# A change to a kernel

A Trainium2 kernel in raw Bass. Each change is traced through the code before it is run; then its result is given, and at the end why.

## The inputs

From the reference program:

~~~python
D_MODEL = 1024
BATCH = 1
SEQ = 1024
DEPTH = 1
CHUNK = 64
Q_BLOCK = 2 * CHUNK
N_META = 16
HEAD_DIM = 64
MIX_WIDTH = D_MODEL
ATTN_WIDTH = MIX_WIDTH // 2
CONV_WIDTH = MIX_WIDTH - ATTN_WIDTH
N_ATTN_HEADS = ATTN_WIDTH // HEAD_DIM
N_MIX_GROUPS = MIX_WIDTH // HEAD_DIM
CONV_K = 3
SPLIT_SIZES = (ATTN_WIDTH, ATTN_WIDTH, ATTN_WIDTH, N_ATTN_HEADS, CONV_WIDTH, CONV_WIDTH, CONV_WIDTH)
IN_WIDTH = sum(SPLIT_SIZES)
N_GROUPS = 4
EXPERTS_PER_GROUP = 8
N_EXPERTS = N_GROUPS * EXPERTS_PER_GROUP
TOP_K = 2
D_EXPERT = D_MODEL // 2
MOE_BLOCK = 128
EPS = 1e-6
kernel_name = "hymba_fox_shortconv_hmoe_block"
_drawn_inputs = setup_inputs
def setup_inputs(seed: int = 0) -> dict:
    key = jax.random.key(seed)
    ks = jax.random.split(key, 20)
    f32 = jnp.float32
    nrm = lambda k, shape, scale: jax.random.normal(k, shape, f32) * scale
    return {
        'x': nrm(ks[0], (BATCH, SEQ, D_MODEL), 1.0),
        'meta_tokens': nrm(ks[1], (N_META, D_MODEL), 1.0),
        'attn_norm': 1.0 + nrm(ks[2], (DEPTH, D_MODEL), 0.02),
        'w_in': nrm(ks[3], (DEPTH, D_MODEL, IN_WIDTH), D_MODEL ** -0.5),
        'b_forget': jax.random.uniform(ks[4], (DEPTH, N_ATTN_HEADS), f32, 1.0, 4.0),
        'conv_w': nrm(ks[5], (DEPTH, CONV_K, CONV_WIDTH), CONV_K ** -0.5),
        'mix_norm': 1.0 + nrm(ks[6], (DEPTH, MIX_WIDTH), 0.02),
        'w_out': nrm(ks[7], (DEPTH, MIX_WIDTH, D_MODEL), MIX_WIDTH ** -0.5),
        'ffn_norm': 1.0 + nrm(ks[8], (DEPTH, D_MODEL), 0.02),
        'w_router_group': nrm(ks[9], (DEPTH, D_MODEL, N_GROUPS), D_MODEL ** -0.5),
        'b_router_group': nrm(ks[10], (DEPTH, N_GROUPS), 0.01),
        'w_router_expert': nrm(ks[11], (DEPTH, D_MODEL, N_EXPERTS), D_MODEL ** -0.5),
        'b_router_expert': nrm(ks[12], (DEPTH, N_EXPERTS), 0.01),
        'w_gate': nrm(ks[13], (DEPTH, N_EXPERTS, D_MODEL, D_EXPERT), D_MODEL ** -0.5),
        'w_up': nrm(ks[14], (DEPTH, N_EXPERTS, D_MODEL, D_EXPERT), D_MODEL ** -0.5),
        'w_down': nrm(ks[15], (DEPTH, N_EXPERTS, D_EXPERT, D_MODEL), D_EXPERT ** -0.5),
        'final_norm': 1.0 + nrm(ks[16], (D_MODEL,), 0.02),
    }
def setup_inputs(seed=0):
    import zlib
    import numpy as np
    out = dict(_drawn_inputs(seed))
    spreads = {}
    factors = {'ffn_norm': 3.03, 'b_router_group': 6.559, 'b_router_expert': 6.368, 'final_norm': 2.858}
    for name, (base, spread) in spreads.items():
        noise = np.random.default_rng([zlib.crc32(name.encode()), seed]).standard_normal(out[name].shape)
        drawn = base * np.exp(spread * noise) if base else spread * noise
        out[name] = __import__('jax').numpy.asarray(drawn.astype(out[name].dtype))
    for name, factor in factors.items():
        out[name] = (out[name] * factor).astype(out[name].dtype)
    return out
~~~

## The kernel

This version passes the check below. Parts that the changes do not touch are left out, as marked.

~~~python
import concourse.bass as bass
from concourse import mybir
from contextlib import ExitStack
F32 = mybir.dt.float32
F32R = mybir.dt.float32r
BF16 = mybir.dt.bfloat16
I32 = mybir.dt.int32
ACT = mybir.ActivationFunctionType
ALU = mybir.AluOpType
AX = mybir.AxisListType
P = 128
SEQ, META, D = 1024, 16, 1024
L = SEQ + META
NT = SEQ // P
KD = D // P
# ... lines 16 to 23 left out
BLK = 96
OVB = 2 * SEQ // BLK // 2 * 2 + 2
NBLK = NE + OVB
UNITS, UNIT = 6, 2048
NB_LESS = SEQ // BLK
BANK = 512
CH = 348
LP = 3 * CH
CHUNKS = [(b * CH, CH) for b in range(3)]
# ... lines 33 to 44 left out
def wait_apart(eng, sem, value, passed):
    eng.wait_ge(sem, value)
    eng.sem_inc(passed, 1)
class Core:
    def __init__(self, nc, ctx):
        self.nc, self.ctx, self.scope, self.spent = nc, ctx, ctx, []
# ... lines 51 to 57 left out
    def ps(self, ctx, name, shape, dt=F32):
        return ctx.enter_context(self.nc.psum_tensor(name, shape, dt))
def constants(c, nc, begin):
    made = c.sem("const_made")
    steps = [
        (c.ident, 0.0), (c.maskneg, 0.0), (c.blkavg, 0.0), (c.tri, 1.0), (c.ones_bf, 1.0), (c.ident_bf, 0.0)]
    with nc.Block() as block:
# ... lines 65 to 81 left out
        def _(dve):
            dve.wait_ge(made, len(steps))
            nc.vector.memset(c.blkavg[0:HD, 0:HD], 1.0 / HD)
            nc.vector.memset(c.blkavg[HD:P, HD:P], 1.0 / HD)
            nc.vector.memset(c.eps[:], EPS)
def three_passes(nc, out, xh, xl, wh, wl, first, last):
    nc.tensor.matmul(out, xh, wh, start=first, stop=False)
    nc.tensor.matmul(out, xh, wl, start=False, stop=False)
    return nc.tensor.matmul(out, xl, wh, start=False, stop=last)
PASSES = 3 * KD
def project(nc, c, outs, wh, wl, cols, m=P, a=0, b=PASSES):
    for n_pass in range(a, b):
        k = n_pass // 3
        w, z = ((wh, c.zh), (wh, c.zl), (wl, c.zh))[n_pass % 3]
# ... lines 96 to 101 stand in the diff
    if i % 2:
        if len(groups[-1]) <= 2:
            groups[-1].append("meta")
        else:
            groups.append(["meta"])
    return groups
def mixers(c, nc, x, meta_tokens, attn_norm, w_in, b_forget, conv_w, mix_norm):
    GR = [tile_groups(i) for i in range(NT)] * 2
    STEPS = 2 * NT
    before = [sum(len(g) for g in GR[:s]) for s in range(STEPS + 1)]
# ... lines 112 to 116 left out
    WT = 6
    NEXT = WT
    cuts = [(0, 8, 12, 16, 20, PASSES)] + [(0, 5, 10, 15, 20, PASSES)] * 2
    filler = {5 * t + a: (3 + t, cuts[t][a], cuts[t][a + 1]) for t in range(3) for a in range(5)}
    filler.update({STEPS - 1: (NEXT, 0, 7), STEPS: (NEXT, 7, 16), STEPS + 1: (NEXT, 16, PASSES)})
    with ExitStack() as ctx:
        raw = [c.sb(ctx, f"a_raw{s}", [P, KD, P], F32) for s in range(2)]
        wh = [c.sb(ctx, f"a_wh{t}", [P, KD, P], F32R) for t in range(2)]
        wl = [c.sb(ctx, f"a_wl{t}", [P, KD, P], F32R) for t in range(2)]
        qs = c.sb(ctx, "a_qs", [P, 2, SEQ], F32R)
# ... lines 127 to 134 left out
        tp = [c.sb(ctx, f"a_tp{s}", [P, L], F32) for s in range(2)]
        meta_probs = c.sb(ctx, "a_meta_probs", [P, META], F32)
# ... lines 137 to 140 left out
        den = c.sb(ctx, "a_den", [P, STEPS], F32)
        rden = c.sb(ctx, "a_rden", [P, STEPS], F32)
        taps = c.sb(ctx, "v_taps", [P, TAPS * FT], F32)
        u = c.sb(ctx, "v_u", [P, LP], F32)
        cv = c.sb(ctx, "v_cv", [P, LP], F32)
        f_w, f_wh, f_wl = (c.sb(ctx, "f_" + n, [P, KD, HEADS], dt) for n, dt in (("w", F32), ("wh", F32R), ("wl", F32R)))
        f_bias = c.sb(ctx, "f_bias", [HEADS, 1], F32)
        f_y, f_mag, f_soft, f_log, f_cum, f_one = (b[0:HEADS, 0:L] for b in (u, cv, tp[0], o, tp[1], cb))
        F = {n: c.sem("f_" + n) for n in ("w_in", "w_hi", "w_lo", "multiplied", "y_done", "mag_done", "exp_done",
# ... lines 150 to 161 stand in the diff
        rows = [META] + [P] * NT
        starts = [0] + [META + t * P for t in range(NT)]
        xt = [c.mx[:, s, :] for s in range(3)]
        zt = [c.mx[:, 3 + s, :] for s in range(3)]
        gain = c.mx[:, 6, :]
        ss, ms, rs = (c.sb(ctx, "n_" + n, [P, PIECES], F32) for n in ("ss", "ms", "rs"))
        ring = [pt[:], po[:], pj[:, 2 * BANK:3 * BANK]]
        N = {n: c.sem("n_" + n) for n in ("gain_in", "squared", "logged", "rooted", "scaled", "turned", "hi", "lo", "mixg_in")}
        x_in = [c.sem(f"n_x_in{s}") for s in range(3)]
# ... lines 171 to 173 left out
        def load_first_weights(sp, t):
            col = (Q0, K0)[t]
            sp.dma_start(raw[t][:], w_in[0, :, col:col + P].rearrange("(k p) n -> p k n", p=P)).then_inc(raw_in[t], 16)
# ... lines 177 to 184 left out
        def banks(ps):
            return [ps[:, b * BANK:b * BANK + CH] for b in range(3)]
        def turned_half(n, h):
            return ring[(2 * n + h) % 3].rearrange("p (k t) -> p k t", t=P)[:, :, 0:rows[n]]
        def in_chunks(sb):
            return sb.rearrange("p (b n) -> p b n", n=CH)
        def by_chunk(ps):
            return ps.rearrange("p (b n) -> p b n", n=BANK)[:, :, 0:CH]
        halves = [pj[:, 0:BANK], pj[:, BANK:2 * BANK]]
        q_cols = [(META, BANK), (META + BANK, BANK)]
        OUTS = [halves, banks(s3), banks(pj), banks(pj), banks(pj), halves, halves]
        COLS = [q_cols, CHUNKS, CHUNKS, CHUNKS, CHUNKS, q_cols, q_cols]
# ... lines 197 to 199 left out
        def width(i):
            return META + P * (i + 1)
        def sides(final):
            cuts = (0, BANK, SEQ) if final else (0, SEQ)
            return list(enumerate(zip(cuts, cuts[1:])))
        with nc.Block() as block:
            @block.sync
            def _(sp):
                def load(i, t):
                    sp.wait_ge(S["split_lo"], i * WT + (t + 1))
                    col = (Q0, K0, V0, X0, C0, B0, Q0 + P, K0 + P)[t]
                    sp.dma_start(raw[t % 2][:], w_in[0, :, bass.ds(i * P + col, P)].rearrange("(k p) n -> p k n", p=P)
# ... lines 212 to 228 left out
                def pair(i, final):
                    def bias(h):
# ... lines 231 to 234 left out
                    bias(0)
                    for t in range(3, WT):
                        load(i, t)
                    bias(1)
                    for t in range(WT, WT + 2):
# ... lines 240 to 245 left out
            def _(pool):
                pool.wait_ge(S["blanks_made"], 7)
                rows = [c.xrows[r:r + HD, :] for r in range(0, (NE + 2) * BLK, HD)] + [c.yrows[r:r + HD, :] for r in range(NE * BLK, NBLK * BLK, HD)]
                for n, to in enumerate(rows):
                    if n % 5 == 0:
                        pool.wait_ge(S["projected"], 4 + n // 5)
                    pool.dma_start(to, kl[lower, 1, 0:D].bitcast(F32)).then_inc(c.rows_blanked, 16)
                pool.wait_ge(c.rows_blanked, 16 * len(rows))
            @block.scalar
            def _(act):
                nc.scalar.preload_act_table_set(LN_AND_EXP)
                nc.scalar.activation(ident_r[:], c.ident[:], ACT.Copy).then_inc(S["masks_made"], 1)
                nc.scalar.activation(mask_r[:], c.maskneg[:], ACT.Copy).then_inc(S["masks_made"], 1)
                def split_high(i, t):
                    act.wait_ge(raw_in[t % 2], i * (16 * WT // 2) + 16 * (t // 2 + 1))
                    act.wait_ge(S["projected"], i * WT + (t + 1))
                    nc.scalar.activation(wh[t % 2][:], raw[t % 2][:], ACT.Copy).then_inc(S["split_hi"], 1)
                def root(n):
# ... lines 264 to 270 left out
                    nc.scalar.activation(ms[0:m, at], ss[0:m, at], ACT.Ln, scale=1.0 / D, bias=c.eps[0:m, 0:1]
# ... lines 272 to 274 left out
                def turned_high(n):
                    for h in range(2):
                        act.wait_ge(N["turned"], 2 * n + h + 1)
                        nc.scalar.activation(c.zh[:, 4 * h:4 * h + 4, starts[n]:starts[n] + rows[n]],
                                             turned_half(n, h), ACT.Copy).then_inc(N["hi"], 1)
# ... lines 280 to 282 left out
                nc.scalar.activation(f_wh[:], f_w[:], ACT.Copy).then_inc(F["w_hi"], 1)
# ... lines 284 to 296 left out
                nc.scalar.activation(f_soft, f_mag, ACT.Ln, bias=1.0).then_inc(F["soft_done"], 1)
                def pair(i, final):
                    def split(t):
                        split_high(i, t)
                    def projected(t):
                        act.wait_ge(S["projected"], i * WT + (t + 3))
                    def softmax(s):
                        w = width(s % NT)
                        act.wait_ge(S["topped"], i * STEPS + (STEPS + s + 1))
                        nc.scalar.activation(tp[s % 2][:, 0:w], tp[s % 2][:, 0:w], ACT.Exp, bias=ntop[:, s:s + 1],
                                             accum_out=den[:, s:s + 1]).then_inc(S["probs"], 1)
                    projected(0)
                    nc.scalar.activation(qs[lower, 0, :], pj[lower, 0:SEQ], ACT.Copy, scale=HD ** -0.5)
                    nc.scalar.activation(qs[upper, 1, :], pj[upper, 0:SEQ], ACT.Copy, scale=HD ** -0.5).then_inc(S["q_hi"], 1)
                    split(2)
                    projected(1)
                    for h in range(2):
                        for to in (own_half[h], other_half[h]):
# ... lines 315 to 323 stand in the diff
                        f = own_half[h]
                        nc.scalar.activation(v2[:, 0:NT, h, f], vt[:, :, f], ACT.Copy)
                        last = nc.scalar.activation(v2[0:META, NT, h, f], s3[0:META, 2 * BANK + f.start:2 * BANK + f.stop],
                                                    ACT.Copy)
                    last.then_inc(S["v_hi"], 1)
                    split(4)
                    for s in range(STEPS + 2):
                        if s == 5:
                            projected(3)
                            nc.scalar.activation(in_chunks(cv[:]), by_chunk(pj[:]), ACT.Copy).then_inc(S["x_copied"], 1)
                            split(5)
                        if s >= 3 and s % 2 == 1:
# ... lines 336 to 338 left out
                            nc.scalar.activation(half[g % 2][own_half[h], :],
                                                 po[other_half[h], 0:2 * P],
                                                 ACT.Copy).then_inc(S["half_copied"], 1)
                        if s == 0:
                            softmax(0)
                        if 1 <= s <= STEPS:
# ... lines 345 to 347 left out
                            for a, group in enumerate(GR[r]):
                                n = before[r] + a
                                act.wait_ge(S["turned"], i * NGR + (n + 1))
                                cols = slice((r % 2) * P, (r % 2) * P + P)
                                tiles = [kt for kt in group if kt != "meta"]
                                if tiles:
                                    ins = nc.scalar.activation(
                                        pth[:, tiles[0]:tiles[-1] + 1, cols],
                                        pt[:, 0:len(tiles) * P].rearrange("p (t q) -> p t q", q=P), ACT.Copy)
                                if "meta" in group:
                                    at = len(tiles) * P
                                    ins = nc.scalar.activation(pth[0:META, NT, :], pt[0:META, at:at + 2 * P], ACT.Copy)
# ... lines 360 to 362 left out
                        if s == 10 and not final:
                            split(NEXT)
                        if s == STEPS - 1:
                            act.wait_ge(S["gated"], i + 1)
                            nc.scalar.activation(u[:, 0:SEQ], cv[:, 0:SEQ], ACT.Square).then_inc(S["c_squared"], 1)
                            if not final:
                                split(NEXT + 1)
                        if s == STEPS:
                            act.wait_ge(S["c_averaged"], i + 1)
                            nc.scalar.activation(u[:, 0:SEQ], s3[:, 0:SEQ], ACT.Ln, bias=c.eps[:, 0:1]).then_inc(S["c_ln"], 1)
                            act.wait_ge(S["c_ln"], i + 1)
                            nc.scalar.activation(u[:, 0:SEQ], u[:, 0:SEQ], ACT.Exp, scale=-0.5).then_inc(S["c_rooted"], 1)
                    for n, (a, b) in sides(final):
                        act.wait_ge(S["o_scaled"], i + (n + 1))
# ... lines 377 to 383 stand in the diff
                    pair(i, False)
                pair(PAIRS - 1, True)
            @block.vector
            def _(dve):
                chain = Chain(dve, S["own"])
                link = chain.link
                dve.sem_inc(S["split_lo"], 2)
                dve.sem_inc(S["topped"], STEPS)
                dve.sem_inc(S["o_added"], 1)
                def split_low(i, t):
                    dve.wait_ge(S["split_hi"], i * WT + (t + 1))
                    nc.vector.tensor_tensor(wl[t % 2][:], raw[t % 2][:], wh[t % 2][:].bitcast(F32),
                                            ALU.subtract).then_inc(S["split_lo"], 1)
                for blank in (kl[lower, 1, :], kl[upper, 0, :], v2[:, NT, :, :], pth[:, NT, :], ptl[:, NT, :]):
                    nc.vector.memset(blank.bitcast(F32), 0.0).then_inc(S["blanks_made"], 1)
                link(nc.vector.memset(f_one, 1.0))
                nc.vector.memset(c.zh[:, :, L:LP].bitcast(F32), 0.0).then_inc(S["blanks_made"], 1)
                nc.vector.memset(c.zl[:, :, L:LP].bitcast(F32), 0.0).then_inc(S["blanks_made"], 1)
# ... lines 402 to 427 left out
                for b, (at, n) in enumerate((at, min(n, L - at)) for at, n in CHUNKS):
                    last = nc.vector.tensor_scalar(f_y[:, at:at + n], s3[0:HEADS, b * BANK:b * BANK + n], f_bias[:, 0:1],
# ... lines 430 to 437 left out
                dve.wait_ge(S["blanks_made"], 7)
# ... lines 439 to 441 left out
                def pair(i, final):
                    def split(t):
                        split_low(i, t)
                    dve.wait_ge(S["q_hi"], i + 1)
                    nc.vector.scalar_tensor_tensor(out=qs[upper, 0, :], in0=pj[lower, 0:SEQ], scalar=HD ** -0.5,
                                                   in1=qs[lower, 0, :].bitcast(F32), op0=ALU.mult, op1=ALU.subtract)
                    nc.vector.scalar_tensor_tensor(out=qs[lower, 1, :], in0=pj[upper, 0:SEQ], scalar=HD ** -0.5,
                                                   in1=qs[upper, 1, :].bitcast(F32), op0=ALU.mult,
                                                   op1=ALU.subtract).then_inc(S["q_lo"], 1)
                    split(2)
                    dve.wait_ge(S["k_hi"], i + 1)
                    for h in range(2):
                        f = own_half[h]
                        last = nc.vector.tensor_tensor(in_chunks(kl[f, h, :]), by_chunk(s3[f, :]),
                                                       in_chunks(kh[f, h, :]).bitcast(F32), ALU.subtract)
                    last.then_inc(S["k_lo"], 1)
                    split(3)
                    dve.wait_ge(S["v_hi"], i + 1)
                    vt = s3[:, 0:SEQ].rearrange("p (t f) -> p t f", f=P)
                    for h in range(2):
                        f, g = own_half[h], other_half[h]
                        nc.vector.tensor_tensor(v2[:, 0:NT, h, g], vt[:, :, f], v2[:, 0:NT, h, f].bitcast(F32),
                                                ALU.subtract)
                        last = nc.vector.tensor_tensor(v2[0:META, NT, h, g],
# ... lines 466 to 472 stand in the diff
                            if s % 2 == 0:
                                nc.vector.tensor_copy(meta_probs[:], tp[0][:, 0:META]).then_inc(S["meta_kept"], 1)
                        if s < STEPS:
                            h, w = s // NT, width(s % NT)
                            dve.wait_ge(S["scored"], i * STEPS + (s + 1))
                            if s % NT == 0:
                                dve.wait_ge(S["cb_in"], i * 32 + (16 * h + 16))
                            if s % 2 == 0 and s >= 2:
                                dve.wait_ge(S["meta_kept"], i * NPV + s // 2)
                            dve.sem_inc(S["passed"], 1)
                            link(nc.vector.tensor_tensor_reduce(tp[s % 2][:, 0:w], s3[:, 0:w], cb[:, 0:w], 1.0, NEG,
# ... lines 484 to 489 stand in the diff
                            at = (g % (NPV // 2)) * 2 * P
                            dve.wait_ge(S["half_copied"], i * NPV + (g + 1))
                            nc.vector.tensor_tensor(o[f, at:at + 2 * P], po[f, 0:2 * P],
                                                    half[g % 2][f, :], ALU.add).then_inc(S["o_added"], 1)
                        if 1 <= s <= STEPS:
                            r = s - 1
                            for a, group in enumerate(GR[r]):
                                n = before[r] + a
                                dve.wait_ge(S["pt_hi"], i * NGR + (n + 1))
                                cols = slice((r % 2) * P, (r % 2) * P + P)
                                tiles = [kt for kt in group if kt != "meta"]
                                if tiles:
                                    kt = slice(tiles[0], tiles[-1] + 1)
                                    ins = nc.vector.tensor_tensor(
                                        ptl[:, kt, cols], pt[:, 0:len(tiles) * P].rearrange("p (t q) -> p t q", q=P),
                                        pth[:, kt, cols].bitcast(F32), ALU.subtract)
                                if "meta" in group:
                                    at = len(tiles) * P
                                    ins = nc.vector.tensor_tensor(ptl[0:META, NT, :], pt[0:META, at:at + 2 * P],
                                                                  pth[0:META, NT, :].bitcast(F32), ALU.subtract)
                                ins.then_inc(S["pt_lo"], 1)
                        if s == 6:
                            split(5)
                        if s == 9:
                            dve.wait_ge(S["x_copied"], i + 1)
                            dve.wait_ge(S["projected"], i * WT + 7)
                            nc.vector.tensor_tensor(in_chunks(u[:]), in_chunks(cv[:]), by_chunk(pj[:]),
                                                    ALU.mult).then_inc(S["u_done"], 1)
                        if s in (10, 11, 12):
                            t = s - 10
                            src = u[:, META - (TAPS - 1) + t:META - (TAPS - 1) + t + SEQ]
                            w = taps[:, bass.ds(i + t * FT, 1)]
                            if t == 0:
                                dve.wait_ge(S["u_done"], i + 1)
                                link(nc.vector.tensor_scalar(cv[:, 0:SEQ], src, w, None, ALU.mult))
                            else:
                                link(nc.vector.scalar_tensor_tensor(out=cv[:, 0:SEQ], in0=src, scalar=w,
                                                                    in1=cv[:, 0:SEQ], op0=ALU.mult, op1=ALU.add))
                        if s == 13 and not final:
                            split(NEXT)
                        if s == STEPS - 2:
                            dve.wait_ge(S["projected"], i * WT + 8)
                            nc.vector.tensor_tensor(cv[:, 0:SEQ], cv[:, 0:SEQ], pj[:, 0:SEQ], ALU.mult).then_inc(S["gated"], 1)
                        if s == STEPS:
# ... lines 534 to 536 left out
                            nc.vector.tensor_copy(tp[0][:, 0:SEQ].rearrange("p (t h f) -> p t h f", t=NT, h=2),
                                                  rden[:].rearrange("p (h t o) -> p t h o", h=2, o=1).to_broadcast(
                                                      [P, NT, 2, HD])).then_inc(S["rden_done"], 1)
                            if not final:
                                split(NEXT + 1)
                    def mix(value, root, col, a=0, b=SEQ):
                        return nc.vector.scalar_tensor_tensor(
                            out=c.mx[:, bass.ds(i + col, 1), a:b].rearrange("p o t -> p (o t)"), in0=value[:, a:b],
                            scalar=c.mixg[:, bass.ds(i + col, 1)], in1=root[:, a:b], op0=ALU.mult, op1=ALU.mult)
                    dve.wait_ge(S["spread"], i + 1)
                    dve.wait_ge(S["o_added"], i * NPV + (NPV + 1))
                    ins = nc.vector.tensor_tensor(o[:, 0:BANK], o[:, 0:BANK], s3[:, 2 * BANK:3 * BANK], ALU.mult)
                    if final:
                        ins.then_inc(S["o_scaled"], 1)
                    nc.vector.tensor_tensor(o[:, BANK:SEQ], o[:, BANK:SEQ], pt[:], ALU.mult).then_inc(S["o_scaled"], 1)
                    dve.wait_ge(S["c_rooted"], i + 1)
                    link(mix(cv, u, PAIRS))
                    for n, (a, b) in sides(final):
                        dve.wait_ge(S["rooted"], i + (n + 1))
                        mix(o, tp[1], 0, a, b).then_inc(S["mixed"], 1)
# ... lines 557 to 562 left out
            def _(pe):
                pe.sem_inc(S["projected"], 2)
                def scores(s):
                    h, q = s // NT, s % NT
                    ps, w = s3, width(q)
                    pieces = [(a, min(BANK, w - a)) for a in range(0, w, BANK)]
                    for at, n in pieces:
                        for k in (kh, kl):
                            mm = nc.tensor.matmul(ps[:, at:at + n], qs[:, h, q * P:(q + 1) * P], k[:, h, at:at + n],
                                                  start=k is kh, stop=k is kl)
                        a = max(at, w - P)
                        if a < at + n:
                            mm = nc.tensor.matmul(ps[:, a:at + n], ident_r[:], mask_r[:, a - (w - P):at + n - (w - P)],
                                                  start=False, stop=True, skip_group_check=True)
                    mm.then_inc(S["scored"], 1)
                def tile(i, t, a=0, b=PASSES):
                    if a == 0:
                        pe.wait_ge(S["split_lo"], i * WT + (t + 3))
                    mm = project(nc, c, OUTS[t], wh[t % 2], wl[t % 2], COLS[t], a=a, b=b)
                    if b == PASSES:
                        mm.then_inc(S["projected"], 1)
                pe.wait_ge(S["masks_made"], 2)
                pe.wait_ge(S["blanks_made"], 7)
                def turn(n):
                    m = rows[n]
                    pe.wait_ge(N["scaled"], n + 1)
                    for h in range(2):
                        if 2 * n + h >= 3:
                            pe.wait_ge(N["lo"], 2 * n + h - 2)
                        for k in range(4):
                            mm = nc.tensor.transpose(turned_half(n, h)[:, k, :], zt[n % 3][0:m, (4 * h + k) * P:(4 * h + k + 1) * P],
                                                     c.ident[0:m, 0:m])
                        mm.then_inc(N["turned"], 1)
                def forget(b, lo=0, hi=PASSES):
                    return project(nc, c, [s3[0:HEADS, b * BANK:b * BANK + CH]], f_wh, f_wl, [CHUNKS[b]], HEADS, lo, hi)
                def first_q(b, lo=0, hi=PASSES):
                    return project(nc, c, [halves[b]], wh[0], wl[0], [q_cols[b]], a=lo, b=hi)
                for n in range(PIECES):
                    turn(n)
# ... lines 602 to 605 left out
                    if n == 5:
                        forget(0, 12, PASSES)
                        pe.wait_ge(S["split_lo"], 3)
                        pe.wait_ge(N["lo"], 2 * 5)
                    if 5 <= n <= 7:
                        first_q(0, 8 * (n - 5), 8 * (n - 4))
                pe.wait_ge(N["lo"], 2 * 7)
                forget(1)
                pe.wait_ge(N["lo"], 2 * PIECES)
                forget(2).then_inc(F["multiplied"], 1)
# ... lines 616 to 624 stand in the diff
                            return [None] * 3
# ... lines 626 to 646 stand in the diff
                        parts = filler_parts(s)
                        if s == 0:
                            fill(parts[0])
                            pe.wait_ge(S["v_lo"], i + 1)
                        if s < STEPS:
                            if s >= 1:
                                pe.wait_ge(S["topped"], i * STEPS + (STEPS + s))
                            scores(s)
                        if s >= 1:
                            fill(parts[0])
                        if s >= 3 and s % 2 == 1:
# ... lines 658 to 661 left out
                            out = po[:, 0:2 * P]
# ... lines 663 to 671 left out
                        if 1 <= s <= STEPS:
                            r = s - 1
                            pe.wait_ge(S["probs"], i * STEPS + (r + 1))
                            for a, group in enumerate(GR[r]):
# ... lines 676 to 679 left out
                                for kt in group:
                                    if kt == "meta":
                                        pe.wait_ge(S["meta_kept"], i * NPV + (r + 1) // 2)
                                        for b, probs in enumerate((meta_probs[:], tp[1][:, 0:META])):
                                            mm = nc.tensor.transpose(pt[0:META, at + b * P:at + (b + 1) * P],
                                                                     probs, c.ident[:])
                                    else:
                                        mm = nc.tensor.transpose(pt[:, at:at + P],
                                                                 tp[r % 2][:, META + kt * P:META + (kt + 1) * P],
                                                                 c.ident[:])
                                    at += P
                                mm.then_inc(S["turned"], 1)
                                fill(parts[1 + a] if a < 2 else None)
                        elif s > STEPS:
                            pe.wait_ge(S["rden_done"], i + 1)
                            pe.wait_ge(S["pt_lo"], i * NGR + NGR)
                            for t in range(NT):
                                out = s3[:, 2 * BANK + t * P:2 * BANK + (t + 1) * P] if t < NT // 2 else \
                                    pt[:, (t - NT // 2) * P:(t - NT // 2 + 1) * P]
                                mm = nc.tensor.transpose(out, tp[0][:, t * P:(t + 1) * P], c.ident[:])
                            mm.then_inc(S["spread"], 1)
                            fill(parts[1])
                            fill(parts[2])
                        else:
                            fill(parts[1])
                            fill(parts[2])
# ... lines 706 to 716 stand in the diff
def output_projection(c, nc, x, w_out, ffn_norm, w_rg, b_rg, w_re, b_re, w_gate, w_up, w_down):
    NR = NG + NE
    SLOTS = 4
    TOP = float(NE * BLK)
    with ExitStack() as ctx:
        raw = [c.raw[s // 2][:, s % 2 * D:(s % 2 + 1) * D] for s in range(SLOTS)]
        wh = c.sb(ctx, "o_wh", [P, KD, D], F32R)
        wl = c.sb(ctx, "o_wl", [P, KD, D], F32R)
# ... lines 725 to 747 left out
        both = f("both", [P, NT, NE], BF16)
        ph = [c.ps(ctx, f"o_ph{s}", [P, D]) for s in range(2)]
        pz = c.ps(ctx, "o_pz", [P, D])
        pl = c.ps(ctx, "o_pl", [P, BANK])
        pr = c.ps(ctx, "o_pr", [P, BANK])
        S = {n: c.sem("o_" + n) for n in ("w_hi", "w_lo", "m_hi", "m_lo", "multiplied", "h2_done", "squared", "logged", "rooted",
                                          "z2_done", "turned", "t_copied", "logits", "logits_out", "made", "marked",
                                          "ranked", "placed", "weighed", "gained", "own")}
# ... lines 756 to 767 left out
        with nc.Block() as block:
            @block.sync
            def _(sp):
# ... lines 771 to 787 left out
                for t in range(NT):
# ... lines 789 to 793 left out
                    if t == 0:
                        sp.wait_ge(S["w_lo"], KD)
                        for e, kind, j in [(0, 0, 2), (0, 1, 3), (0, 2, 4), (0, 3, 5), (1, 0, 0), (1, 1, 1)]:
                            to, src = unit(c.raw[j], kind, e, w_gate, w_up, w_down)
                            sp.dma_start(to, src).then_inc(c.raw_in[j], 16)
# ... lines 799 to 817 left out
            def _(act):
                def mix_high(t):
                    if t >= 2:
                        act.wait_ge(S["multiplied"], 2 * t - 2)
                    nc.scalar.activation(mh[t % 2][:], mix_tile(t), ACT.Copy).then_inc(S["m_hi"], 1)
                def weigh(t):
                    act.wait_ge(S["marked"], t + 1)
                    nc.scalar.activation(gexp[:, t, :], c.logits[:, t, 0:NG], ACT.Exp, bias=ngmax[:, t:t + 1],
# ... lines 826 to 828 left out
                for k in range(KD):
                    act.wait_ge(raw_in[k % SLOTS], 16 * (k // SLOTS + 1))
                    nc.scalar.activation(wh[:, k, :], raw[k % SLOTS], ACT.Copy).then_inc(S["w_hi"], 1)
                    if k == 3:
                        mix_high(1)
                for t in range(NT):
# ... lines 835 to 840 left out
                    nc.scalar.activation(ms[:, at], ss[:, at], ACT.Ln, scale=1.0 / D, bias=c.eps[:, 0:1]).then_inc(S["logged"], 1)
# ... lines 842 to 846 left out
                    nc.scalar.activation(z2t[t % 2][:], pz[:], ACT.Copy).then_inc(S["t_copied"], 1)
# ... lines 848 to 851 left out
            def _(dve):
                link = Chain(dve, S["own"]).link
# ... lines 854 to 899 left out
                for k in range(KD):
                    dve.wait_ge(S["w_hi"], k + 1)
                    V.tensor_tensor(wl[:, k, :], raw[k % SLOTS], wh[:, k, :].bitcast(F32), ALU.subtract).then_inc(S["w_lo"], 1)
# ... lines 903 to 937 left out
            def _(pe):
                def product(t, k, b):
                    n = slice(b * BANK, (b + 1) * BANK)
                    return three_passes(nc, ph[t % 2][:, n], mh[t % 2][:, k, :], ml[t % 2][:, k, :], wh[:, k, n], wl[:, k, n],
# ... lines 942 to 947 left out
                def products(t, b, ks):
                    for k in ks:
                        mm = product(t, k, b)
                    if k == KD - 1:
                        mm.then_inc(S["multiplied"], 1)
# ... lines 953 to 957 left out
                for t in range(NT):
                    ahead = t + 1 < NT
                    if ahead:
# ... lines 961 to 970 left out
                    for k in range(KD):
                        pe.wait_ge(S["h2_done"], 2 * t + k // 4 + 1)
                        mm = nc.tensor.transpose(pz[:, k * P:(k + 1) * P], mix_tile(t)[:, k, :], c.ident[:])
                    mm.then_inc(S["turned"], 1)
                    if ahead:
# ... lines 976 to 983 left out
                    for k in range(KD):
                        mm = nc.tensor.matmul(pl[:, t % 2 * P:t % 2 * P + NR], z2t[t % 2][:, k * P:(k + 1) * P], wrg[:, k, :],
                                              start=k == 0, stop=k == KD - 1)
                    mm.then_inc(S["logits"], 1)
                    if ahead:
# ... lines 989 to 995 left out
def experts(c, nc, ctx, tag, pairs, block0, w_gate, w_up, w_down):
    dynamic = pairs is None
    RING = 4
    raw = c.raw
    if not dynamic:
        wh = [c.sb(ctx, f"{tag}_wh{s}", [P, UNIT], F32R) for s in range(RING)]
        wl = [c.sb(ctx, f"{tag}_wl{s}", [P, UNIT], F32R) for s in range(RING)]
# ... lines 1003 to 1011 left out
        pg = c.ps(ctx, tag + "_pg", [BLK, BANK])
        pu = c.ps(ctx, tag + "_pu", [BLK, BANK])
        px = c.ps(ctx, tag + "_px", [P, D])
        phid = c.ps(ctx, tag + "_phid", [P, BANK])
        py = c.ps(ctx, tag + "_py", [BLK, D])
        p_tot = c.ps(ctx, tag + "_p_tot", [P, BANK])
        c.shared = wh, wl, xg, xh, xl, ids, act_g, hid, hh, hl, ys, pg, pu, px, phid, py, p_tot
    else:
        wh, wl, xg, xh, xl, ids, act_g, hid, hh, hl, ys, pg, pu, px, phid, py, p_tot = c.shared
    f = lambda name, shape, dt=F32: c.sb(ctx, tag + "_" + name, shape, dt)
    over, onee, pairs_f, fits = f("over", [P, NE, NB_LESS]), f("onee", [P, NE]), f("pairs_f", [P, 1]), f("fits", [P, OVB // 2 + 1])
    if dynamic:
        NB = OVB + 1
# ... lines 1025 to 1038 left out
        p_lane, p_tile = px[:, 0:BANK], px[:, BANK:2 * BANK]
    S = {n: c.sem(f"{tag}_{n}") for n in ("w_hi", "w_lo", "unit_used", "x_turned", "x_hi", "x_lo",
                                          "silu_done", "h_done", "h_turned", "h_hi", "h_lo",
                                          "y_copied", "ids_ready", "counted", "made", "placed", "collected", "listed", "ended", "own", "passed")}
# ... lines 1043 to 1049 left out
    def banks4(ap):
        return ap.rearrange("p (b n) -> p b n", n=BANK)[:, :, 0:4 * BLK]
    FIRST, INNER, CLOSING = (2, 0, -4)
    GATE, UP, DOWN = (0, 1), (2, 3), (4, 5)
# ... lines 1054 to 1085 left out
    def split(N, j):
        return N * UNITS + (UNITS + j + 1)
# ... lines 1088 to 1091 left out
    def block_sp(sp):
# ... lines 1093 to 1096 left out
        def step(i, u, N, shift):
# ... lines 1098 to 1107 left out
            for kind in kinds(shift):
# ... lines 1109 to 1111 left out
                if not (shift == FIRST or (isinstance(N, int) and N == 1 and j < 2)):
                    sp.wait_ge(S["w_lo"], split(N, j - UNITS))
                to, src = unit(raw[j], kind, behind if kind in DOWN else e, w_gate, w_up, w_down)
                sp.dma_start(to, src).then_inc(raw_in[j], 16)
        rounds(sp, step, lists)
    def block_pool(pool):
        def gather(slot, column, n):
            nc.gpsimd.tensor_copy(ids[slot][:], row_tokens[:, column]).then_inc(S["ids_ready"], 1)
            wait_apart(pool, S["ids_ready"], n, S["passed"])
# ... lines 1121 to 1142 left out
    def block_act(act):
        def high(N, u, j):
# ... lines 1145 to 1147 left out
            nc.scalar.activation(wh[s][:], raw[j][:], ACT.Copy).then_inc(S["w_hi"], 1)
        def x_high(N, u):
            act.wait_ge(S["x_turned"], N + 2)
            nc.scalar.activation(tiles4(xh[u][:]), banks4(px[:]), ACT.Copy).then_inc(S["x_hi"], 1)
        def y_out(i, u, k, down):
            act.wait_ge(S["unit_used"], down)
            act.wait_ge(stored[u], i * 16 + 16)
            nc.scalar.activation(ys[u][:], py[:], ACT.Copy).then_inc(S["y_copied"], 1)
            act.wait_ge(S["y_copied"], k + 2)
            act.dma_start(c.yrows[bass.ds(k * BLK + block0 * BLK, BLK), :], ys[u][:]).then_inc(stored[u], 16)
        def step(i, u, N, shift):
# ... lines 1159 to 1178 left out
            if shift != FIRST:
# ... lines 1180 to 1182 left out
                nc.scalar.activation(hh[:], phid[:, 0:DE // P * BLK], ACT.Copy).then_inc(S["h_hi"], 1)
            if shift == CLOSING:
                y_out(i - 1, 1, N - 1, used(N, DOWN[1], shift))
                if dynamic:
                    for u in range(2):
                        wait_apart(act, stored[u], i * 16 + 16, S["passed"])
# ... lines 1189 to 1191 left out
    def block_dve(dve):
# ... lines 1193 to 1199 left out
        link = Chain(dve, S["own"]).link
# ... lines 1201 to 1258 left out
        def low(N, u, j):
            s = (UNITS * u + j) % RING
            dve.wait_ge(S["w_hi"], N * UNITS + (j + 1))
            nc.vector.tensor_tensor(wl[s][:], raw[j][:], wh[s][:].bitcast(F32), ALU.subtract).then_inc(S["w_lo"], 1)
# ... lines 1263 to 1291 left out
    def block_pe(pe):
# ... lines 1293 to 1296 left out
        def turn_x(k, slot, arrived):
            pe.wait_ge(gathered[slot], arrived)
            pe.wait_ge(S["x_lo"], k + 1)
            for t in range(KD):
                at = t // 4 * BANK + t % 4 * BLK
                mm = nc.tensor.transpose(px[:, at:at + BLK], xg[slot][:, t * P:(t + 1) * P], c.ident[0:BLK, 0:BLK])
            mm.then_inc(S["x_turned"], 1)
        def into_hidden(N, u, out, both, shift):
            for kind in both:
                s = (UNITS * u + kind + shift) % RING
                pe.wait_ge(S["w_lo"], split(N, kind + shift))
                for b in range(4):
                    k = (kind % 2) * 4 + b
                    n = slice(b * DE, (b + 1) * DE)
                    mm = three_passes(nc, out[:], xh[u][:, k * BLK:(k + 1) * BLK], xl[u][:, k * BLK:(k + 1) * BLK],
                                      wh[s][:, n], wl[s][:, n], k == 0, k == KD - 1)
                mm.then_inc(S["unit_used"], 1)
        def lists(pe):
            pe.wait_ge(S["placed"], 1)
            for out, values in ((p_lane, token_lane), (p_tile, token_tile)):
                for n in range(2 * NT):
                    mm = nc.tensor.matmul(out[0:BLK, 0:NB], in_row[:, n, :], values[:, n, :], start=n == 0,
                                          stop=n == 2 * NT - 1)
            mm.then_inc(S["collected"], 1)
            pe.wait_ge(S["listed"], 1)
        def step(i, u, N, shift):
# ... lines 1323 to 1330 left out
            if shift != FIRST:
                pe.wait_ge(S["h_done"], N + 1)
                pe.wait_ge(S["h_lo"], N)
                for t in range(DE // P):
                    mm = nc.tensor.transpose(phid[:, t * BLK:(t + 1) * BLK], hid[:, t * P:(t + 1) * P],
                                             c.ident[0:BLK, 0:BLK])
                mm.then_inc(S["h_turned"], 1)
# ... lines 1338 to 1340 left out
            if shift != FIRST:
                pe.wait_ge(S["h_lo"], N + 1)
                pe.wait_ge(S["y_copied"], N)
                for kind in DOWN:
                    s = (UNITS * u + kind + shift) % RING
                    pe.wait_ge(S["w_lo"], split(N, kind + shift))
                    for b in range(2):
                        k = (kind - 4) * 2 + b
                        for half in range(2):
                            n = slice(b * D + half * BANK, b * D + (half + 1) * BANK)
                            mm = three_passes(nc, py[:, half * BANK:(half + 1) * BANK], hh[:, k * BLK:(k + 1) * BLK],
                                              hl[:, k * BLK:(k + 1) * BLK], wh[s][:, n], wl[s][:, n], k == 0, k == 3)
                    mm.then_inc(S["unit_used"], 1)
        rounds(pe, step, lists)
    return block_sp, block_pool, block_act, block_dve, block_pe
def combine(c, nc, ctx, final_norm, out):
# ... lines 1357 to 1361 left out
    ph = [c.ps(ctx, f"e_ph{s}", [P, D]) for s in range(NT // 2)]
    S = {n: c.sem("e_" + n) for n in ("gain_in", "added", "summed", "squared", "logged", "rooted", "done", "diagonal", "multiplied")}
# ... lines 1364 to 1376 left out
    def sum_sp(sp):
        sp.dma_start(c.final_gain[:], final_norm[:].partition_broadcast(P)).then_inc(S["gain_in"], 16)
        for t in range(NT):
            sp.wait_ge(S["done"], t + 1)
# ... lines 1381 to 1383 left out
    def sum_act(act):
        nc.scalar.preload_act_table_set(LN_AND_EXP)
        for t in range(NT):
# ... lines 1387 to 1392 left out
            nc.scalar.activation(ms[:, at], ss[:, at], ACT.Ln, scale=1.0 / D, bias=c.eps[:, 0:1]).then_inc(S["logged"], 1)
            act.wait_ge(S["logged"], t + 1)
            nc.scalar.activation(rs[:, at], ms[:, at], ACT.Exp, scale=-0.5).then_inc(S["rooted"], 1)
    def sum_dve(dve):
        def finish(t):
            dve.wait_ge(S["rooted"], t + 1)
            nc.vector.scalar_tensor_tensor(out=res[t % RES][:], in0=total[t], scalar=rs[:, t:t + 1], in1=c.final_gain[:],
                                           op0=ALU.mult, op1=ALU.mult).then_inc(S["done"], 1)
# ... lines 1401 to 1418 left out
    def sum_pe(pe):
        def add(t, b, left, right, j):
            n = slice(b * BANK, (b + 1) * BANK)
# ... lines 1422 to 1427 left out
        for t in range(0, NT, 2):
            for j in range(2):
                pe.wait_ge(y_in[t][j], 16)
                pe.wait_ge(S["diagonal"], t + j + 1)
                for b in range(2):
                    mm = add(t, b, diag[t + j], y[t][j][:, b * BANK:(b + 1) * BANK], 1 + j)
            mm.then_inc(S["multiplied"], 1)
    return sum_sp, sum_pool, sum_act, sum_dve, sum_pe
def program(nc, x, meta_tokens, attn_norm, w_in, b_forget, conv_w, mix_norm, w_out, ffn_norm, w_router_group,
            b_router_group, w_router_expert, b_router_expert, w_gate, w_up, w_down, final_norm, out):
    with ExitStack() as ctx:
# ... lines 1439 to 1442 left out
        c.blkavg = c.sb(ctx, "blkavg", [P, P], F32)
# ... lines 1444 to 1446 left out
        c.eps = c.sb(ctx, "eps", [P, 1], F32)
        c.mx = c.sb(ctx, "mx", [P, KD, SEQ], F32)
# ... lines 1449 to 1462 left out
        c.z2rows = nc.dram_tensor("z2rows", [SEQ, D], F32, kind="Internal").ap()
# ... lines 1464 to 1525 left out
~~~

## The check

Each version is built for the chip and then run in the instruction-level simulator with its race detector on. The run must end, and the outputs must be finite and agree with the reference within bounds. A version can fail by a data race, a semaphore race, a deadlock, NaN or inf, wrong values, a read of memory that it has not written, or a refusal by the build. The simulator fills memory that was never written with NaN and refuses most reads of bytes that still belong to an earlier tile. The race detector takes semaphore waits and drains, with what follows from them, as order. Queue order serves between TensorE's matmuls and transposes, except in the row-tile case below; on another engine it does not order a compute instruction's write after an earlier compute instruction's read, whatever the distance. It also counts as data races, when nothing orders them, two engines on one PSUM bank and 32-partition quadrant, reads included; two matmuls from different row tiles of one tiling mode into one bank and quadrant; and two Pool instructions in which different Q7 cores both read or both write the same 16 partitions, the cores being counted from each operand's start partition. A wait on an engine's compute instruction covers its earlier compute instructions. Most reads of SBUF or PSUM bytes last written under another tensor's name are refused, padding included.

## Change 1, to the kernel above

~~~diff
--- before.py
+++ after.py
@@ -96,6 +96,9 @@
         for out, (at, n) in zip(outs, cols):
             mm = nc.tensor.matmul(out, w[:, k, 0:m], z[:, k, at:at + n], start=n_pass == 0, stop=n_pass == PASSES - 1)
     return mm
+def project_by_chunk(nc, c, outs, wh, wl, cols, turn):
+    project(nc, c, outs, wh, wl, cols, b=turn)
+    return [project(nc, c, [out], wh, wl, [col], a=turn) for out, col in zip(outs, cols)]
 def tile_groups(i):
     full = list(range(i + 1))
     groups = [full[a:a + 4] for a in range(0, i + 1, 4)]
@@ -150,12 +153,12 @@
                                           "soft_done", "log_done", "cum_done", "stored")}
         s3 = c.ps(ctx, "a_s3", [P, 3 * BANK])
         pj = c.ps(ctx, "a_pj", [P, 3 * BANK])
-        pt = c.ps(ctx, "a_pt", [P, BANK])
-        po = c.ps(ctx, "a_po", [P, BANK])
+        po_pt = c.ps(ctx, "a_po_pt", [P, 2 * BANK])
+        po, pt = po_pt[:, 0:BANK], po_pt[:, BANK:2 * BANK]
         names = ("split_hi", "split_lo", "projected", "q_hi", "q_lo", "k_hi", "k_lo", "v_copied", "v_turned", "v_hi",
                  "v_lo", "scored", "topped", "probs", "turned", "pt_hi", "pt_lo", "pv_done", "half_copied", "o_added",
                  "rden_done", "spread", "meta_kept", "o_scaled", "squared", "averaged", "rooted", "mixed", "cb_in", "taps_in",
-                 "x_copied", "u_done", "gated", "c_squared", "c_averaged", "c_rooted", "c_ln", "o_ln", "masks_made", "blanks_made", "own", "passed")
+                 "x_copied", "u_done", "gated", "c_squared", "c_averaged", "c_rooted", "c_ln", "o_ln", "masks_made", "blanks_made", "v_chunks", "own", "passed")
         S = {n: c.sem("a_" + n) for n in names}
         raw_in = [c.sem(f"a_raw_in{s}") for s in range(2)]
         PIECES = 1 + NT
@@ -315,9 +318,14 @@
                             last = nc.scalar.activation(in_chunks(kh[to, h, :]), by_chunk(s3[own_half[h], :]), ACT.Copy)
                     last.then_inc(S["k_hi"], 1)
                     split(3)
-                    projected(2)
                     act.wait_ge(S["mixed"], i + 1)
-                    nc.scalar.activation(in_chunks(o[:]), by_chunk(pj[:]), ACT.Copy).then_inc(S["v_copied"], 1)
+                    for b in range(3):
+                        if b < 2:
+                            act.wait_ge(S["v_chunks"], i * 2 + (b + 1))
+                        else:
+                            projected(2)
+                        nc.scalar.activation(o[:, b * CH:(b + 1) * CH], pj[:, b * BANK:b * BANK + CH], ACT.Copy
+                                             ).then_inc(S["v_copied"], 1)
                     act.wait_ge(S["v_turned"], i + 1)
                     vt = s3[:, 0:SEQ].rearrange("p (t f) -> p t f", f=P)
                     for h in range(2):
@@ -377,7 +385,7 @@
                         nc.scalar.activation(tp[0][:, a:b], o[:, a:b], ACT.Square).then_inc(S["squared"], 1)
                     for n, (a, b) in sides(final):
                         act.wait_ge(S["averaged"], i + (n + 1))
-                        nc.scalar.activation(tp[1][:, a:b], s3[:, a:b], ACT.Ln, bias=c.eps[:, 0:1]).then_inc(S["o_ln"], 1)
+                        nc.scalar.activation(tp[1][:, a:b], po_pt[:, a:b], ACT.Ln, bias=c.eps[:, 0:1]).then_inc(S["o_ln"], 1)
                         act.wait_ge(S["o_ln"], i + (n + 1))
                         nc.scalar.activation(tp[1][:, a:b], tp[1][:, a:b], ACT.Exp, scale=-0.5).then_inc(S["rooted"], 1)
                 with act.Fori(0, PAIRS - 1) as i:
@@ -466,7 +474,6 @@
                                                        s3[0:META, 2 * BANK + f.start:2 * BANK + f.stop],
                                                        v2[0:META, NT, h, f].bitcast(F32), ALU.subtract)
                     last.then_inc(S["v_lo"], 1)
-                    split(4)
                     for s in range(STEPS + 2):
                         if s >= 2 and s <= STEPS:
                             dve.wait_ge(S["turned"], i * NGR + before[s - 1])
@@ -484,6 +491,8 @@
                                                                 ALU.add, ALU.max, top[:, s:s + 1]))
                             nc.vector.tensor_scalar(ntop[:, s:s + 1], top[:, s:s + 1], -1.0, None,
                                                     ALU.mult).then_inc(S["topped"], 1)
+                        if s == 0:
+                            split(4)
                         if s >= 3 and s % 2 == 1:
                             g = (s - 3) // 2
                             f = own_half[g // (NPV // 2)]
@@ -616,9 +625,9 @@
                 first_q(1).then_inc(S["projected"], 1)
                 pe.wait_ge(F["y_done"], 1)
                 def pair(i, final):
-                    def average(sq, done, a=0, b=SEQ):
+                    def average(to, sq, done, a=0, b=SEQ):
                         for at in range(a, b, BANK):
-                            mm = nc.tensor.matmul(s3[:, at:at + BANK], c.blkavg[:], sq[:, at:at + BANK], start=True, stop=True)
+                            mm = nc.tensor.matmul(to[:, at:at + BANK], c.blkavg[:], sq[:, at:at + BANK], start=True, stop=True)
                         mm.then_inc(S[done], 1)
                     def filler_parts(s):
                         if s not in filler or (final and filler[s][0] == NEXT):
@@ -626,21 +635,28 @@
                         t, a, b = filler[s]
                         n = len(GR[s - 1]) if 1 <= s <= STEPS else 1
                         ahead = 0 if a == 0 and s >= 1 else 1
-                        cuts = [a, b, b, b] if s == 0 else [a, a + ahead, a + 3, b] if n >= 2 else [a, a + 2 * ahead, b, b]
+                        cuts = [a, b - 2, b, b] if s == 0 else [a, a, a + 3, b] if n >= 2 else [a, a + 2 * ahead, b, b]
                         return [(t, x, y) if x < y else None for x, y in zip(cuts, cuts[1:])]
                     def fill(part):
                         if part:
                             t, a, b = part
                             if a == 0:
-                                pe.wait_ge(S[("v_copied", "x_copied", "u_done", "gated")[t - 3]], i + 1)
+                                if t == 3:
+                                    pe.wait_ge(S["v_copied"], i * 3 + 3)
+                                else:
+                                    pe.wait_ge(S[("x_copied", "u_done", "gated")[t - 4]], i + 1)
                             tile(i, t, a, b)
-                    pe.wait_ge(S["o_ln"], i)
                     tile(i, 1)
                     pe.wait_ge(S["q_lo"], i + 1)
-                    tile(i, 2)
-                    for name in ("v_copied", "k_lo"):
-                        pe.wait_ge(S[name], i + 1)
+                    pe.wait_ge(S["split_lo"], i * WT + 5)
+                    for b, mm in enumerate(project_by_chunk(nc, c, OUTS[2], wh[0], wl[0], COLS[2], PASSES - 6)):
+                        mm.then_inc(S["v_chunks" if b < 2 else "projected"], 1)
+                    pe.wait_ge(S["k_lo"], i + 1)
+                    whole = (2 * CH - META) // P
+                    pe.wait_ge(S["v_copied"], i * 3 + 2)
                     for t in range(NT):
+                        if t == whole:
+                            pe.wait_ge(S["v_copied"], i * 3 + 3)
                         nc.tensor.transpose(s3[:, t * P:(t + 1) * P], o[:, META + t * P:META + (t + 1) * P], c.ident[:])
                     nc.tensor.transpose(s3[0:META, 2 * BANK:2 * BANK + P], o[:, 0:META], c.ident[:]).then_inc(S["v_turned"], 1)
                     for s in range(STEPS + 2):
@@ -706,11 +722,11 @@
                         if s == STEPS:
                             pe.wait_ge(S["topped"], i * STEPS + (STEPS + STEPS))
                             pe.wait_ge(S["c_squared"], i + 1)
-                            average(u, "c_averaged")
+                            average(s3, u, "c_averaged")
                     pe.wait_ge(S["c_ln"], i + 1)
                     for n, (a, b) in sides(final):
                         pe.wait_ge(S["squared"], i + (n + 1))
-                        average(tp[0], "averaged", a, b)
+                        average(po_pt, tp[0], "averaged", a, b)
                 with pe.Fori(0, PAIRS - 1) as i:
                     pair(i, False)
                 pair(PAIRS - 1, True)
~~~

### Trace

1. The hunks in order.
 - `project_by_chunk` is new: passes 0 to `turn` over all outputs, then the remaining passes one output at a time.
 - `pt` and `po` become views of one two-bank PSUM tensor `po_pt` (po = its bank 0, pt = bank 1), and the semaphore `v_chunks` is added.
 - ACT: the V copy from `pj` to `o` becomes three copies, gated by `v_chunks`, `v_chunks`, `projected`; `v_copied` rises by 3 per pair.
 - ACT: the `o_ln` Ln reads `po_pt` instead of `s3`.
 - DVE: `split(4)` moves from before the step loop to s == 0, after `topped`.
 - PE: `average` takes a target; filler cuts change; `fill` waits `i * 3 + 3` for t = 3; `pe.wait_ge(S["o_ln"], i)` is dropped; tile 2 goes chunkwise; the V transposes wait in two stages; the attention average goes to `po_pt`.

2. Space and views. Earlier PSUM use was 3 + 3 + 1 + 1 = 8 banks; now it is 3 + 3 + 2 = 8. `s3`, `pj` and `po_pt` are whole banks, so each view is exactly one bank. `ring = [pt[:], po[:], pj[:, 2 * BANK:3 * BANK]]` slices views, as the third entry already does with its rearrange. Each write and read is now under the single name `po_pt`, so no byte changes owner.

3. Does the split projection accumulate properly? PASSES = 24 and turn = 18. Passes 0 to 17 write three outputs in three `pj` banks, start only at pass 0. Then chunk 0 gets passes 18 to 23 with stop at 23, then chunks 1 and 2. The three groups sit in different banks, so no start clears another's bits. Weight choice still follows `n_pass % 3`. The sum is unchanged.

4. The increments. The comprehension returns the last matmul of each chunk; after all are issued, each gets its `then_inc`: chunks 0 and 1 to `v_chunks`, chunk 2 to `projected`. An increment on the matmul itself fires at completion, as the Trainium skill's PSUM page requires. `projected` starts at 2, `first_q(1)` makes 3, tile 1 makes 4, chunk 2 makes 5; `projected(2)` waits i*6+5. `v_chunks` stands at 2i before pair i, and ACT waits 2i+1 and 2i+2. Each of the two semaphores has one incrementing engine here.

5. Can ACT's read meet a PE write in one bank? ACT copy 0 reads bank 0 of `pj` while PE is in banks 1 and 2; copy 1 reads bank 1 while PE writes bank 2. The next writer of `pj` is filler tile 3. Its first part at s = 0 is (3,0,6) and has a == 0, so `pe.wait_ge(S["v_copied"], i * 3 + 3)` covers all three reads. PE's start on `pj` still follows `q_lo` i+1, and the weights follow `split_lo` i*6+5, which is what `tile(i, 2)` waited for.

6. The V transposes. `whole` = (696 − 16)//128 = 5. For t = 4 the columns are 528 to 656, below 696, so two copies suffice. For t = 5 they are 656 to 784, crossing 696, and the third wait stands before it. The later tiles and the meta columns 0 to 16 are covered too. ACT's write of columns 696 to 1044 is disjoint from what t < 5 reads. The overwrite of `s3` follows `k_lo` i+1, which itself follows `k_hi`. ACT's write into `o` still follows `mixed` i+1.

7. The filler cuts. s = 0: [0,6,8,8], so part 0 before the scores, part 1 in the last else-branch. s = 1: GR[0] is one group, cuts [8,10,12,12]. s = 5 has five tiles, two groups: [0,0,3,5]; part 0 is None and the a == 0 part runs after the first group, waiting for `x_copied`, index 4−4. s = 10 gives t = 5, `u_done`. s = 15 gives t = 6, `gated`, cuts [0,0,3,7]. s = 16 has three groups: [7,7,10,16], parts 1 and 2 both filled. s = 17: [16,18,24,24]. All passes run once, in order.

8. Could moving `split(4)` starve someone? At s = 0 DVE needs `scored` i*16+1. PE reaches it after part (3,0,6), needing `split_lo` i*6+6, which is `split(3)`, issued before `v_hi`. `v_lo` is incremented before the loop. SP's loads for t = 3, 4, 5 need 4, 5, 6 (plus 6i), none needing `split(4)`; load 6 needs 7, later. The lines inside `bias` are left out. `split(4)` then needs `split_hi` i*6+5 from ACT, which issues it before its softmax(0). Its first consumer, tile 4, waits i*6+7 at s = 5. No cycle.

9. Its buffers: `wl[0]` is overwritten after ACT waited for `projected` i*6+5, hence after tile 2's reads; `wh[0]` and `raw[0]` belong to t = 4 until load 6, which waits for the 7. That closes without any reliance on queue distance.

10. The dropped `o_ln` wait. It guarded `s3` against the attention Ln read, which is now of `po_pt`. Remaining `s3` readers at the pair's end: ACT's `c_ln` read, waited by `pe.wait_ge(S["c_ln"], i + 1)`; DVE's `s3[:, 2 * BANK:3 * BANK]` product, which precedes `o_scaled`, then ACT's Square, then PE's `squared` wait. Both stand before the next pair's `tile(i, 1)`.

11. Who guards `po_pt` against that Ln read instead? The next pair's first write to `pt` is the s = 1 transposes, behind `pe.wait_ge(S["probs"], i * STEPS + (r + 1))`. ACT's first Exp of that pair is later than the previous pair's Ln, and a wait on an engine's compute instruction covers its earlier compute instructions. `po` is first written at s = 3, later still on PE. At s = 0 only `s3` and `pj` are written. The read is ordered.

12. The average itself. Non-final: `squared` i+1 follows `o_scaled`, which follows DVE's reads of `pt` and, by `o_added`, of `po`; ACT's half copies also precede. Final: side 0 writes only bank 0 while DVE may still read `pt` in bank 1; side 1 waits for `squared` i+2, after the second `o_scaled`. ACT's Ln of side 0 reads bank 0 while PE writes bank 1. Both averages start with start=True, so no stale sum is added.

13. Values: `averaged` feeds the same columns a:b of Ln, 1024 float32 over two adjacent banks, as `s3[:, 0:SEQ]` did. The three V copies reproduce the `in_chunks`/`by_chunk` mapping, 348 columns each. Other waits on `v_copied`, were any in lines left out, cannot be judged; the printed waits have all been rescaled.

14. Weighing. No printed line gives a race, cycle or wrong index. The riskiest new access is the `o_ln` read of `po_pt` without its old PE wait, closed by the `probs` wait at s = 1. A lesser doubt is the late `then_inc` on already issued matmuls, on which the Trainium skill does not say. The forecast is a pass.

Verdict before the run: it passes the check (chance of passing: 85 in 100).

### Result

The version passed the check. It also gave the right result on a Trainium2 chip.

## Why change 1 passed

A near version failed with a data race:

~~~text
PsumBankConflict: PSUM bank conflict (core 0): PE WRITE(a_pt_po) and the earlier DVE READ(a_pt_po) both use PSUM bank 6, partitions 0-31, and nothing orders them: the earlier instruction is DVE instruction #526 and engine PE is only synchronized with DVE instructions through #525.
Prior Instruction I-1701 : DVE TensorTensor out=[dt.float32@a_o_set+512:[[1044, 128], [1, 512]]] in=[dt.float32@a_o_set+512:[[1044, 128], [1, 512]], dt.float32@a_pt_po_set:[[1024, 128], [1, 512]]] op=AluOpType.mult  update:S[a_o_scaled]++1
[cut]
~~~

From that version to this one:

~~~diff
--- before.py
+++ after.py
@@ -154,6 +154,6 @@
         s3 = c.ps(ctx, "a_s3", [P, 3 * BANK])
         pj = c.ps(ctx, "a_pj", [P, 3 * BANK])
-        pt_po = c.ps(ctx, "a_pt_po", [P, 2 * BANK])
-        pt, po = pt_po[:, 0:BANK], pt_po[:, BANK:2 * BANK]
+        po_pt = c.ps(ctx, "a_po_pt", [P, 2 * BANK])
+        po, pt = po_pt[:, 0:BANK], po_pt[:, BANK:2 * BANK]
         names = ("split_hi", "split_lo", "projected", "q_hi", "q_lo", "k_hi", "k_lo", "v_copied", "v_turned", "v_hi",
                  "v_lo", "scored", "topped", "probs", "turned", "pt_hi", "pt_lo", "pv_done", "half_copied", "o_added",
@@ -386,5 +386,5 @@
                     for n, (a, b) in sides(final):
                         act.wait_ge(S["averaged"], i + (n + 1))
-                        nc.scalar.activation(tp[1][:, a:b], pt_po[:, a:b], ACT.Ln, bias=c.eps[:, 0:1]).then_inc(S["o_ln"], 1)
+                        nc.scalar.activation(tp[1][:, a:b], po_pt[:, a:b], ACT.Ln, bias=c.eps[:, 0:1]).then_inc(S["o_ln"], 1)
                         act.wait_ge(S["o_ln"], i + (n + 1))
                         nc.scalar.activation(tp[1][:, a:b], tp[1][:, a:b], ACT.Exp, scale=-0.5).then_inc(S["rooted"], 1)
@@ -727,5 +727,5 @@
                     for n, (a, b) in sides(final):
                         pe.wait_ge(S["squared"], i + (n + 1))
-                        average(pt_po, tp[0], "averaged", a, b)
+                        average(po_pt, tp[0], "averaged", a, b)
                 with pe.Fori(0, PAIRS - 1) as i:
                     pair(i, False)
~~~

It holds because of the order of the two halves: `po, pt = po_pt[:, 0:BANK], po_pt[:, BANK:2 * BANK]`. In the final pair, `sides` gives two halves. The first average waits `squared` i+1, which follows only the first `o_scaled`, the product with `s3`. The second product, `o[:, BANK:SEQ]` times `pt[:]`, may still be reading `pt`.

Here the first half overwrites `po`. Its last DVE reads lie before `dve.wait_ge(S["o_added"], i * NPV + (NPV + 1))`, and so before the first product. The second half overwrites `pt` only after `squared` i+2, hence after the second `o_scaled`.

The near version had `pt, po = pt_po[:, 0:BANK], pt_po[:, BANK:2 * BANK]`, so its first average wrote `pt`. The message fits: DVE #526 is the product writing `a_o_set+512`, reading the first 512 columns of `a_pt_po_set` and updating `a_o_scaled`. PE was ordered only through #525, likely the first product. The PE write is not printed in full; likely it is the first-half average.

The Trainium skill's PSUM page and the message give the rule: two engines on one bank and quadrant need an order.

The trace in hindsight. Step 12 decided it: in the final pair side 0 writes "only bank 0 while DVE may still read `pt` in bank 1", and side 1 waits for `squared` i+2. That is the exact place where the near version broke. Step 8 rested on left-out lines for `bias`, and step 13 for other waits on `v_copied`; the pass shows that none of them breaks the checked run. Step 14 left open the late `then_inc` on matmuls already issued; the build and the run accept it. Step 14 named the `o_ln` read as riskiest, while the near version's run shows the half order of step 12 to be a tighter place.

To carry over. When two PSUM tiles are joined and reused as one output written in halves, check for each half separately which readers its own semaphore value covers; the order of the views within the tensor can decide it.
